# A change to a kernel

A Trainium2 kernel in raw Bass. Each change is traced through the code before it is run; then its result is given, and at the end why.

## The inputs

From the reference program:

~~~python
D_MODEL = 1024
BATCH = 1
SEQ = 512
DEPTH = 2
DEC_BATCH = 1
DEC_SEQ = 2048
PAST_LEN = 128
H_A = 6
HEAD_A = 64
A_W = H_A * HEAD_A
LORA_W = 64
LORA_A = 64
DECAY_SCALE = math.exp(-0.5)
H_B = 6
D_NOPE = 64
D_ROPE = 32
D_QK = D_NOPE + D_ROPE
D_V = 64
B_W = H_B * D_V
Q_RANK = 192
KV_RANK = 128
ROPE_THETA = 10000.0
Q_BLOCK = 128
C_GROUPS = 4
C_W = 256
C_GW = C_W // C_GROUPS
CHUNK = 128
D_MIX = A_W + B_W + C_W
CONV_W = 3
A_CONV_COLS = 3 * A_W + 2 * LORA_W + 2 * LORA_A
IN_COLS = A_CONV_COLS + A_W + Q_RANK + KV_RANK + D_ROPE + B_W + 3 * C_W
NORM_EPS = 1e-6
GN_EPS = 64e-5
kernel_name = "hybrid_rwkv7_mla_gmlp_encoder"
_drawn_inputs = setup_inputs
def setup_inputs(seed: int = 0) -> dict:
    key = jax.random.key(seed)
    ks = jax.random.split(key, 32)
    n = lambda i, shape: jax.random.normal(ks[i], shape, jnp.float32)
    D = D_MODEL
    conv_base = jnp.array([0.25, 1.0, 0.25], jnp.float32)[None, :, None]
    return {
        'x_prompt': n(0, (BATCH, SEQ, D)),
        'x_sample': n(1, (DEC_BATCH, DEC_SEQ, D)),
        'c_prompt': n(2, (BATCH, D)),
        'c_sample': n(3, (DEC_BATCH, D)),
        'norm_w': 1.0 + 0.02 * n(4, (DEPTH, D)),
        'ada_w': n(5, (DEPTH, D, 3 * D)) * (0.5 * D ** -0.5),
        'ada_b': 0.1 * n(6, (DEPTH, 3 * D)),
        'w_in': n(7, (DEPTH, D, IN_COLS)) * D ** -0.5,
        'conv_a': conv_base + 0.1 * n(8, (DEPTH, CONV_W, A_CONV_COLS)),
        'decay_w0': 0.5 * n(9, (DEPTH, 2, A_W)),
        'decay_up': n(10, (DEPTH, 2, LORA_W, A_W)) * (0.5 * LORA_W ** -0.5),
        'iclr_a0': 0.5 * n(11, (DEPTH, 2, A_W)),
        'iclr_up': n(12, (DEPTH, 2, LORA_A, A_W)) * (0.5 * LORA_A ** -0.5),
        'k_k': 0.85 + 0.05 * n(13, (DEPTH, A_W)),
        'k_a': 1.0 + 0.05 * n(14, (DEPTH, A_W)),
        'r_k': 0.1 * n(15, (DEPTH, H_A, HEAD_A)),
        'gn_w': 1.0 + 0.02 * n(16, (DEPTH, A_W)),
        'gn_b': 0.02 * n(17, (DEPTH, A_W)),
        'q_norm_w': 1.0 + 0.02 * n(18, (DEPTH, Q_RANK)),
        'w_uq': n(19, (DEPTH, Q_RANK, H_B * D_QK)) * Q_RANK ** -0.5,
        'kv_norm_w': 1.0 + 0.02 * n(20, (DEPTH, KV_RANK)),
        'w_ukv': n(21, (DEPTH, KV_RANK, H_B * (D_NOPE + D_V))) * KV_RANK ** -0.5,
        'qk_q_norm_w': 1.0 + 0.02 * n(22, (DEPTH, D_QK)),
        'qk_k_norm_w': 1.0 + 0.02 * n(23, (DEPTH, D_QK)),
        'sgu_ln_w': 1.0 + 0.02 * n(24, (DEPTH, C_W)),
        'sgu_ln_b': 0.02 * n(25, (DEPTH, C_W)),
        'w_s': n(26, (DEPTH, C_GROUPS, CHUNK, CHUNK)) * (0.5 * CHUNK ** -0.5),
        'b_s': 1.0 + 0.1 * n(27, (DEPTH, C_GROUPS, CHUNK)),
        'w_out': n(28, (DEPTH, D_MIX, D)) * D_MIX ** -0.5,
    }
def setup_inputs(seed=0):
    import zlib
    import numpy as np
    out = dict(_drawn_inputs(seed))
    spreads = {}
    factors = {'norm_w': 3.784,
     'decay_up': 3.206,
     'k_k': 200.0,
     'k_a': 3.819,
     'gn_w': 187.608,
     'gn_b': 190.743,
     'q_norm_w': 26.461,
     'w_uq': 3.477,
     'kv_norm_w': 29.683,
     'qk_q_norm_w': 29.965,
     'qk_k_norm_w': 27.729,
     'sgu_ln_w': 52.528,
     'sgu_ln_b': 48.112,
     'b_s': 12.842}
    for name, (base, spread) in spreads.items():
        noise = np.random.default_rng([zlib.crc32(name.encode()), seed]).standard_normal(out[name].shape)
        drawn = base * np.exp(spread * noise) if base else spread * noise
        out[name] = __import__('jax').numpy.asarray(drawn.astype(out[name].dtype))
    for name, factor in factors.items():
        out[name] = (out[name] * factor).astype(out[name].dtype)
    return out
~~~

## The kernel

This version passes the check below. Parts that the changes do not touch are left out, as marked.

~~~python
import itertools
import math
from contextlib import ExitStack, contextmanager
import numpy as np
import concourse.bass as bass
from concourse import mybir
F32 = mybir.dt.float32
ALU = mybir.AluOpType
ACT = mybir.ActivationFunctionType
AX = mybir.AxisListType
P = 128
D = 1024
KD = D // P
T0, T1 = 512, 2048
T = T0 + T1
G = 512
NG = T // G
TPG = G // P
NT = T // P
LAYERS = 2
HA, DH = 6, 64
BA = HA * DH // P
CH = 64
NCONV = 11
# ... lines 25 to 27 left out
HB, DQK, DN, DR, DV = 6, 96, 64, 32, 64
# ... lines 29 to 31 left out
SUB = 32
C_NORM, C_CONV, C_W0, C_A0, C_KK, C_KA, C_RK, C_GNW, C_GNB, C_QN, C_KVN, C_BS, C_QKW, C_ADAB, C_ALL = np.cumsum(
    [0, 8, 33, 6, 6, 3, 3, 3, 3, 3, 2, 1, 4, 2, 16]).tolist()
R_ADAB, R_QKW, R_LNW, R_LNB, R_ALL = np.cumsum([0, 3 * D, 2 * DQK, CW, CW]).tolist()
K_ID, K_BD, K_MA, K_KX, K_LV, K_RST, K_HS, K_HT, K_ALL = np.cumsum(
# ... lines 37 to 39 left out
        self.order, self.at, self.n, self.banks, self.base = [], {}, {"act": 0, "dve": 0}, banks, base
    def add(self, label, engine):
        self.n[engine] += 1
        self.at[label] = len(self.order)
# ... lines 44 to 55 left out
def stage(nc, names):
    with ExitStack() as ctx:
        sems = [ctx.enter_context(nc.semaphore(f"{n}_{next(STAGES)}")) for n in names.split()]
        with nc.Block() as block:
            yield (block, *sems)
        for s in sems:
            nc.sync.sem_clear(s)
        nc.all_engine_barrier()
# ... lines 64 to 72 left out
def build(nc, d):
    ctx = ExitStack()
    with ctx:
        def sb(name, shape, c=ctx):
            return c.enter_context(nc.sbuf_tensor(name, shape, F32))
        ps = ctx.enter_context(nc.psum_tensor("ps", [P, 8, 512], F32))
        kc = sb("kc", [P, K_ALL])
        cols = [sb(f"col{l}", [P, C_ALL]) for l in range(LAYERS)]
        sg = sb("sg", [P, KD, 2])
        amod = sb("amod", [P, 2, 2, KD])
        eps = sb("eps", [P, 4])
        ident = kc[:, K_ID:K_ID + P]
        sems = [dict(nc=nc, d=d, ps=ps, kc=kc, col=cols[l], amod=amod, eps=eps, ident=ident) for l in range(LAYERS)]
        wt_in = ctx.enter_context(nc.semaphore("wt_in"))
        late_in = ctx.enter_context(nc.semaphore("late_in"))
        for l in range(LAYERS):
            with nc.sbuf_tensor(f"w_tokens{l}", [P, KD, WT], F32) as wt:
                with nc.sbuf_tensor(f"w_features{l}", [P, KD, WF], F32) as wf:
                    feature_projection(l, wf, wt, wt_in, cols, sg, **sems[l])
                token_projection(l, wt, wt_in, **sems[l])
            rwkv_scan(l, **sems[l])
            with ExitStack() as weights:
                late = [weights.enter_context(nc.sbuf_tensor(f"{n}{l}", shape, F32))
# ... lines 96 to 107 stand in the diff
    bias = lambda n: col[:, C_ADAB + n * KD:C_ADAB + (n + 1) * KD].unsqueeze(1).to_broadcast([P, 2, KD])
    v.tensor_tensor(amod[:, :, 0, :], made[:, :, KD:2 * KD], bias(1), ALU.add).then_inc(summed, 1)
    v.wait_ge(summed, 1)
    v.scalar_tensor_tensor(amod[:, :, 0, :], amod[:, :, 0, :], 1.0, col[:, C_NORM:C_NORM + KD].unsqueeze(1).to_broadcast([P, 2, KD]),
                           ALU.add, ALU.mult).then_inc(summed, 1)
    v.tensor_tensor(amod[:, :, 1, :], made[:, :, 0:KD], bias(0), ALU.add).then_inc(summed, 1)
def feature_projection(l, wf, wt, wt_in, cols, sg, nc, d, ps, kc, col, amod, eps, ident):
    NS, NO = 4, 4
    blocks = list(range(NFB))
    uses = Uses()
    order = []
    for g in range(NG):
        if g == 0:
            order += [("h", 0, k) for k in range(KD)]
        for m in blocks:
# ... lines 123 to 126 left out
            order.append(("gate", 0, 0))
    for u in order:
# ... lines 129 to 135 stand in the diff
        return G + 1 if g == NG - 1 else G
    with ExitStack() as ctx:
        def sb(name, shape):
            return ctx.enter_context(nc.sbuf_tensor(f"feat{l}_" + name, shape, F32))
        x = sb("x", [P, TPG, D])
# ... lines 141 to 145 left out
        ss = sb("ss", [P, 3, TPG])
        squares = sb("squares", [P, D])
# ... lines 148 to 157 stand in the diff
            def emptied(eng, u):
                name, n = uses.emptied(u)
                eng.wait_ge(out_of[name], n)
            @block.sync
            def _(sp):
                def load_x(g):
                    if g:
                        sp.wait_ge(filled, uses.ready(("h", g - 1, KD - 1)))
                    sp.dma_start(x[:, :, :], (d["x"] if l == 0 else d["xs"])[g * G:(g + 1) * G, :].rearrange("(j p) n -> p j n", p=P)).then_inc(x_in, 16)
                def store_conv(g, m):
                    n = NCONV * g + m
                    sp.wait_ge(conv, n + 1)
                    sp.dma_start(d["zf"][m * P:(m + 1) * P, g * G + 1:g * G + 1 + width(g)], co[n % NO][:, 0:width(g)]).then_inc(o_sent[n % NO], 16)
                def store_gate(g, m):
                    n = BA * g + m
                    emptied(sp, ("f", g, NCONV + m))
                    sp.dma_start(d["zf"][(NCONV + m) * P:(NCONV + m + 1) * P, g * G + 2:g * G + 2 + G], go[n % 2][:, :]).then_inc(g_sent[n % 2], 16)
                load_x(0)
                if l == 0:
# ... lines 177 to 183 stand in the diff
                    sp.wait_ge(made, 1)
                sp.dma_start(ada_g, d["ada_w"][:, l * KD:(l + 1) * KD, 2 * D:3 * D]).then_inc(ada_g_in, 16)
                for g in range(NG):
# ... lines 187 to 194 left out
                    if g == 0:
                        sp.wait_ge(gate_s, 1)
                        emptied(sp, ("gate", 0, 0))
                        for c in range(2):
                            sp.dma_start(d["gate"][:, 512 * c:512 * (c + 1)], gr[64 * c:64 * c + 2, :]).then_inc(gate_sent, 16)
                        sp.wait_ge(filled, uses.ready(("gate", 0, 0)))
                        sp.dma_start(wt[:, :, :], d["w_t"][:, l * KD:(l + 1) * KD, :]).then_inc(wt_in, 16)
                sp.wait_ge(gate_sent, 32)
# ... lines 203 to 238 left out
            def _(a):
# ... lines 240 to 247 left out
                def middle(g, m):
# ... lines 249 to 252 left out
                    a.activation(co[n % NO][:, 0:width(g)], z[n % NS][:, 1:1 + width(g)], ACT.Copy,
                                 scale=col[:, C_CONV + NCONV + m:C_CONV + NCONV + m + 1]).then_inc(centre, 1)
                if l == 0:
                    a.dma_start(ct[:, :, :], d["c"]).then_inc(c_in, 16)
                    for n in range(LAYERS):
                        a.dma_start(cols[n][:, :], d["cols"][n * P:(n + 1) * P, :]).then_inc(c_in, 16)
                    a.dma_start(kc[:, :], d["consts"]).then_inc(consts_in, 16)
                for c in range(2):
                    n0 = R_ADAB + 2 * D + 512 * c
                    a.dma_start(gb[64 * c:64 * c + 2, :], d["rows"][l:l + 1, n0:n0 + 512].to_broadcast([2, 512])).then_inc(bias_in, 16)
                if l == 0:
# ... lines 264 to 269 stand in the diff
                        b = ps[:, uses.bank(("f", g, m)), :]
                        if m < NCONV:
# ... lines 272 to 275 left out
                            a.activation(z[n % NS][:, 2:G + 2], b, ACT.Copy).then_inc(act_out, 1)
                        else:
# ... lines 278 to 280 left out
                            a.activation(go[n % 2][:, :], b, ACT.Copy).then_inc(act_out, 1)
# ... lines 282 to 286 left out
            def _(v):
# ... lines 288 to 299 left out
                def side_taps(g, m):
                    n = NCONV * g + m
                    out, src, w = co[n % NO], z[n % NS], width(g)
                    before, after = (col[:, C_CONV + t * NCONV + m:C_CONV + t * NCONV + m + 1] for t in (0, 2))
                    v.wait_ge(centre, n + 1)
                    if g == T0 // G:
                        v.scalar_tensor_tensor(out[:, 0:1], src[:, 0:1], before, out[:, 0:1], ALU.mult, ALU.add)
                        v.scalar_tensor_tensor(out[:, 2:w], src[:, 2:w], before, out[:, 2:w], ALU.mult, ALU.add).then_inc(tapped, 1)
                        v.wait_ge(tapped, n + 1)
                        v.scalar_tensor_tensor(out[:, 1:w], src[:, 3:w + 2], after, out[:, 1:w], ALU.mult, ALU.add).then_inc(conv, 1)
                    else:
                        v.scalar_tensor_tensor(out[:, 0:w], src[:, 0:w], before, out[:, 0:w], ALU.mult, ALU.add).then_inc(tapped, 1)
                        v.wait_ge(tapped, n + 1)
                        v.scalar_tensor_tensor(out[:, 0:w], src[:, 2:w + 2], after, out[:, 0:w], ALU.mult, ALU.add).then_inc(conv, 1)
                v.memset(carry[:, 0, :, :], 0.0).then_inc(zeroed, 1)
                if l == 0:
                    v.memset(eps[:, 0:3], -0.5).then_inc(setd, 1)
                    v.memset(eps[:, 3:4], 1.0).then_inc(setd, 1)
                normalise(0)
# ... lines 319 to 324 stand in the diff
                    modulate(0, k)
                for g in range(NG):
                    for m in blocks:
# ... lines 328 to 333 left out
                    if g == 0:
                        u = ("gate", 0, 0)
                        v.wait_ge(bias_in, 32)
                        v.wait_ge(filled, uses.ready(u))
                        for c in range(2):
                            rows = slice(64 * c, 64 * c + 2)
                            v.tensor_tensor(gr[rows, :], ps[rows, uses.bank(u), :], gb[rows, :], ALU.add).then_inc(dve_out if c else gate_s, 1)
            @block.tensor
            def _(pe):
                if l == 0:
                    pe.wait_ge(consts_in, 16)
                for u in order:
# ... lines 346 to 349 left out
                    if l == 0 and u == ("h", 0, BANK_M):
                        pe.wait_ge(silu, 1)
                        for n in range(KD):
# ... lines 353 to 358 stand in the diff
                        if i == 0:
                            pe.wait_ge(normed, TPG * (g + 1))
                        for j in range(TPG):
                            last = pe.transpose(b[:, j * P:(j + 1) * P], x[:, j, i * P:(i + 1) * P], ident)
                    elif name == "gate":
                        pe.wait_ge(ada_g_in, 16)
                        for k in range(KD):
                            for c in range(2):
                                last = pe.matmul(b[64 * c:64 * c + 2, :], sg[:, k, :], ada_g[:, k, 512 * c:512 * (c + 1)], start=(k == 0), stop=(k == KD - 1))
# ... lines 368 to 375 left out
                    last.then_inc(filled, 1)
def token_projection(l, wt, wt_in, nc, d, ps, kc, col, amod, eps, ident):
    NC8 = G // CH
    NB, NH = 3, 3
    HALF = (slice(0, CH), slice(CH, P))
# ... lines 381 to 384 left out
    tiles = Uses(4, 0)
# ... lines 386 to 411 left out
    with ExitStack() as ctx:
        def sb(name, shape):
            return ctx.enter_context(nc.sbuf_tensor(f"prep{l}_" + name, shape, F32))
# ... lines 415 to 426 left out
        sg = sb("sg", [P, BA, G])
# ... lines 428 to 430 left out
        sc = sb("sc", [P, BA, 4, G])
# ... lines 432 to 434 left out
        Z = sb("Z", [NP, SUB, 2 * SUB])
        prod = sb("prod", [NP, 2 * 256])
        with stage(nc, "up h_in0 h_in1 h_in2 rk_in0 rk_in1 val_in low_in ga_in z_filled z_out piece_sent0 piece_sent1 piece_sent2 "
# ... lines 438 to 444 left out
            def half(tensor, e):
# ... lines 446 to 455 left out
                    return sp.dma_start(tile_, d["zf"][m0 * P:m1 * P, g * G + 2:g * G + 2 + G].rearrange("(m p) t -> p m t", p=P))
# ... lines 457 to 557 left out
            def _(a):
# ... lines 559 to 570 left out
                def powers(g, e):
                    a.wait_ge(decayed, 2 * g + e + 1)
                    at = 1 if e == 0 else 0
                    a.activation(pw[:, :, :, at:at + CH], ip[:, :, :].rearrange("p m (c t) -> p m c t", t=CH), ACT.Exp, scale=-DECAY).then_inc(inverse, 1)
                    a.activation(ip[:, :, :], ip[:, :, :], ACT.Exp, scale=DECAY).then_inc(inverse, 1)
                def blocks_out(g, e):
                    if g:
                        a.wait_ge(l_sent, 16 * 2 * TPG * g)
                    for pair in range(2):
# ... lines 580 to 582 left out
                        for n in range(P // SUB):
                            rows = slice(SUB * n, SUB * (n + 1))
# ... lines 585 to 647 left out
            def _(pe):
# ... lines 649 to 669 left out
                def blocks(g, e):
                    pe.wait_ge(scaled_out, 2 * g + e + 1)
                    for pair in range(2):
# ... lines 673 to 675 left out
                        for j in range(2):
                            for m in range(BA):
                                for p in range(2):
                                    t0 = (2 * pair + j) * P + CH * p
                                    for o in range(2):
                                        c0 = CH * (BA * j + m)
                                        rows, cols_ = sc[HALF[o], m, 0, t0:t0 + CH], sc[HALF[o], m, 2, t0:t0 + CH]
                                        if e:
                                            rows, cols_ = cols_, rows
# ... lines 685 to 729 left out
            def _(v):
# ... lines 731 to 745 left out
                def direction(g, e):
                    at, before = (1, 0) if e == 0 else (0, 1)
# ... lines 748 to 770 left out
                def solve(g):
# ... lines 772 to 777 left out
                    flat = Z[:, :, :].rearrange("p i c -> p (i c)")
# ... lines 779 to 798 left out
                for g in range(NG):
# ... lines 800 to 808 left out
                    for m in range(BA):
                        u = ("bonus", g, m)
                        v.wait_ge(filled, uses.ready(u))
                        v.tensor_tensor(val[:, m, :], ps[:, uses.bank(u), :], val[:, m, :], ALU.mult).then_inc(dve_out, 1)
                    decay_sums(g, 0)
                    for m in range(BA):
                        u = ("inv", g, m)
                        v.wait_ge(filled, uses.ready(u))
                        v.tensor_tensor(kk[:, m, :], ps[:, uses.bank(u), :], kk[:, m, :], ALU.mult).then_inc(dve_out, 1)
                    v.wait_ge(dve_out, 2 * BA * (g + 1))
                    direction(g, 0)
                    v.wait_ge(silu, g + 1)
                    for m in range(BA):
                        last = v.scalar_tensor_tensor(val[:, m, :], val[:, m, :], col[:, C_GNB + m:C_GNB + m + 1], ga[:, m, :], ALU.add, ALU.mult)
# ... lines 823 to 826 left out
                    direction(g, 1)
                solve(NG - 1)
# ... lines 829 to 835 stand in the diff
    def fresh(q, e):
        return q in ((0, T0 // P) if e == 0 else (0, T1 // P))
# ... lines 838 to 841 left out
    def step(q):
        nxt = q + 1
        more = nxt < NT
        T = [[("T", nxt, m)] if more else [] for m in range(BA)]
        A = [[("A", nxt, m)] if more else [] for m in range(BA)]
        ys, xts = solve(nxt) if more else ([], [])
# ... lines 848 to 856 left out
    last_q = NT - 1
# ... lines 858 to 863 left out
    at, emptied_by, bank_of, bank_before = {}, {}, {}, {}
# ... lines 865 to 868 left out
        at[u], emptied_by[u] = n, (eng, counts[eng])
# ... lines 870 to 877 left out
    with ExitStack() as ctx:
        def sb(name, shape):
            return ctx.enter_context(nc.sbuf_tensor(f"scan{l}_" + name, shape, F32))
        src = [sb(f"src{n}", [P, 2, BA, 4, P]) for n in range(3)]
        vf = [sb(f"vf{n}", [P, 2, BA, P]) for n in range(2)]
        pend = [sb(f"pend{n}", [P, 2, BA, 2]) for n in range(3)]
# ... lines 884 to 890 left out
        xc = [sb(f"xc{n}", [P, 2, 2, HA * SUB]) for n in range(2)]
# ... lines 892 to 896 left out
        S = [sb(f"S{n}", [P, 2, BA, CH]) for n in range(4)]
# ... lines 898 to 911 left out
        sq = work[:, 0:NH2 * DQK].rearrange("p (h f) -> p h f", f=DQK)
        rt = work[:, 0:2 * NH2 * DR].rearrange("p (n h f) -> p n h f", n=2, h=NH2)
# ... lines 914 to 924 stand in the diff
            def wait_for(eng, *label):
                name, n = emptied_by[label]
                eng.wait_ge(emptied[name], n)
            def wait_pe(eng, *label):
# ... lines 929 to 940 stand in the diff
                            t0 = tile(q, e) * P + CH * p
# ... lines 942 to 948 stand in the diff
                    sp.dma_start(rope[:, q % 2, :], d["rope"][rows, :]).then_inc(z_in[q % 2], 16)
# ... lines 950 to 956 left out
                def store_out(q):
                    wait_for(sp, "O", q)
                    for s in range(2):
                        for p in range(2):
                            e = p ^ s
# ... lines 962 to 974 stand in the diff
                        if q:
                            wait_pe(sp, "R", q - 1, 1)
                            sp.wait_ge(pend_m, q)
# ... lines 978 to 984 stand in the diff
                        load_z(q + 2)
# ... lines 986 to 990 left out
                sp.wait_ge(qk_sent, 16 * NT)
# ... lines 992 to 998 stand in the diff
                        for s in range(2):
                            at_mask = K_KX + (2 * kind + s) * CH
                            mask = kc[:, at_mask:at_mask + CH].rearrange("p (n c) -> p n c", c=SUB).unsqueeze(1).to_broadcast([P, HA, CH // SUB, SUB])
                            block_ = xc[q % 2][:, kind, s, :].rearrange("p (h c) -> p h c", c=SUB).unsqueeze(2).to_broadcast([P, HA, CH // SUB, SUB])
                            p.tensor_tensor(tensor[q % 2][:, s, :, :].rearrange("p h (n c) -> p h n c", c=SUB), block_, mask, ALU.mult).then_inc(spread, 1)
                def between_blocks(q):
                    wait_for(p, "A", q, BA - 1)
                    for s in range(2):
                        if q:
                            wait_pe(p, "Y", q - 1, s)
# ... lines 1009 to 1015 stand in the diff
                        for e in range(2):
                            last = p.tensor_copy(pends[q % 2][:, s, e, :], pend[q % 3][:, e, :, s ^ e])
                    last.then_inc(pend_m, 1)
                def weighted_tables(q):
# ... lines 1020 to 1022 left out
                    for n in range(2):
                        angle = rope[:, q % 2, n * DR:(n + 1) * DR].unsqueeze(1).unsqueeze(1).to_broadcast([P, 2, HB, DR])
                        last = p.tensor_tensor(tw[:, n, :, :, :], wr[:, n, :, :].unsqueeze(2).to_broadcast([P, 2, HB, DR]), angle, ALU.mult)
# ... lines 1026 to 1031 left out
                def head_roots(q):
                    p.wait_ge(summed, q + 1)
# ... lines 1034 to 1041 left out
                turned = wr[:, 0, :, :].rearrange("p s (x f) -> p s x f", x=2)
# ... lines 1043 to 1055 left out
            def _(a):
# ... lines 1057 to 1065 left out
                for u in order:
# ... lines 1067 to 1125 left out
                    elif name == "QK":
                        (n,) = rest
                        a.activation(qT[:, HB * n:HB * (n + 1), :].rearrange("p (k h) t -> p k (h t)", k=2), pair(u, 3 * P)[0:DQK, :, :], ACT.Copy,
                                     scale=col[0:DQK, C_QKW + n:C_QKW + n + 1]).then_inc(act_out, 1)
            @block.vector
            def _(v):
# ... lines 1132 to 1142 left out
                part = qk[:, :, DN:DQK]
                turned = part.rearrange("p h (x f) -> p h x f", x=2)[:, :, ::-1, :]
                def scale_heads(q):
                    v.wait_ge(roots, 2 * q + 2)
                    ch.link(v.tensor_tensor(qk[:, :, :], qk[:, :, :], sn[:, 0, :].unsqueeze(2).to_broadcast([P, NH2, DQK]), ALU.mult))
# ... lines 1148 to 1156 left out
                for u in order:
# ... lines 1158 to 1180 left out
                    elif name == "S":
# ... lines 1182 to 1199 left out
                        scaled.then_inc(dve_out, 1)
                    elif name == "O":
# ... lines 1202 to 1206 left out
                                                   ps[:, bank_of[u] + s, 0:HA * CH].rearrange("p (o m i) -> p o m i", o=2, i=CH),
                                                   o1[:, s, :, :].rearrange("p (o m) i -> p o m i", o=2), ALU.add)
# ... lines 1209 to 1219 stand in the diff
            @block.tensor
            def _(pe):
                pe.wait_ge(zeroed, 3)
                for u in order:
                    name, q, *rest = u
# ... lines 1225 to 1228 left out
                    b = ps[:, b0, :]
                    x, t, mt = src[q % 3], tok[q % 2], mats[q % 2]
# ... lines 1231 to 1237 stand in the diff
                    elif name == "A":
                        (m,) = rest
                        for kind in (2, 3):
                            for e in range(2):
                                for p in range(2):
                                    c0 = 256 * (p ^ e) + 128 * (kind - 2)
                                    for o in range(2):
                                        last = pe.matmul(ps[HALF[p], b0 + o, c0:c0 + 128], x[HALF[o], e, m, kind, HALF[p]],
                                                         x[HALF[o], e, m, 0:2, HALF[p]], start=True, stop=True)
                    elif name == "Y":
                        (s,) = rest
                        pe.wait_ge(masked, 2 * q + s + 1)
                        pe.wait_ge(spread, 4 * (q + 1))
# ... lines 1251 to 1335 left out
def mla_attention(l, late, late_in, nc, d, ps, kc, col, amod, eps, ident):
# ... lines 1337 to 1341 left out
    NS = len(slots)
# ... lines 1343 to 1352 left out
    due, at = [], 0
# ... lines 1354 to 1370 left out
    with ExitStack() as ctx:
        def sb(name, shape):
            return ctx.enter_context(nc.sbuf_tensor(f"att{l}_" + name, shape, F32))
# ... lines 1374 to 1384 left out
        sums = sb("sums", [P, 2, GROUPS, TPG, 2])
# ... lines 1386 to 1395 left out
        bank = lambda b: ps[:, b, :].rearrange("p (j c) -> p j c", c=P)
        with stage(nc, "in0 in1 first_in v_in0 v_in1 scored maxed exps turned act_t dve_t summed o_out o_turned normed sent0 sent1 zeroed chain") as (
                block, in0, in1, first_in, v_in0, v_in1, scored, maxed, exps, turned, act_t, dve_t, summed, o_out, o_turned, normed, sent0, sent1, zeroed, chain):
            arrived, v_in, sent = (in0, in1), (v_in0, v_in1), (sent0, sent1)
# ... lines 1400 to 1580 left out
def out_projection(l, late, late_in, cols, sg, nc, d, ps, kc, col, amod, eps, ident):
# ... lines 1582 to 1597 left out
    with ExitStack() as ctx:
        def sb(name, shape):
            return ctx.enter_context(nc.sbuf_tensor(f"fin{l}_" + name, shape, F32))
        R4 = range(TPG)
        gate = sb("gate", [P, 2, D])
# ... lines 1603 to 1605 left out
        x = [sb(f"x{j}", [P, D]) for j in R4]
# ... lines 1607 to 1609 left out
        tmp = sb("tmp", [P, 2, G])
        st = sb("st", [P, TPG, 8])
# ... lines 1612 to 1624 stand in the diff
            def wait_for(eng, label):
                name, n = uses.emptied(label)
# ... lines 1627 to 1629 left out
            @block.sync
            def _(sp):
                def load(n):
                    b = n % TPG
                    rows = slice(n * P, (n + 1) * P)
                    sp.dma_start(oa[b][:, 0, :], d["oa"][rows, :]).then_inc(arrived[b], 16)
                    sp.dma_start(oa[b][:, 1, :], d["oa"][T + n * P:T + (n + 1) * P, :]).then_inc(arrived[b], 16)
                    sp.dma_start(z[b][:, :], d["zt"][rows, Z_GB:WT]).then_inc(arrived[b], 16)
                    sp.dma_start(ob[b][:, :], d["ob"][rows, :]).then_inc(rest[b], 16)
                    sp.dma_start(x[b][:, :], residual_of[rows, :]).then_inc(rest[b], 16)
# ... lines 1640 to 1644 left out
                for s in range(2):
                    sp.dma_start(gate[:, s, :], d["gate"][s:s + 1, :].to_broadcast([P, D])).then_inc(gate_in, 16)
                for n in range(1, TPG):
                    load(n)
                for n in range(NT):
# ... lines 1650 to 1654 left out
                    sp.dma_start(result_to[n * P:(n + 1) * P, :], x[b][:, :]).then_inc(sent[b], 16)
                    if n + TPG < NT:
# ... lines 1657 to 1663 stand in the diff
            def _(a):
                def turned_out(u):
                    name, n = u
                    b0, nb = (3, 3) if name == "yb" else (6, 2)
                    a.wait_ge(filled, uses.ready(u))
                    a.activation(yT[n % TPG][:, b0:b0 + nb, :].rearrange("p b t -> p (b t)"), ps[:, uses.bank(u), 0:nb * P], ACT.Copy).then_inc(act_out, 1)
                for n in range(NT):
                    b, k = here(n)
                    a.wait_ge(arrived[b], 48 * k)
                    a.activation(z[b][:, 0:BW], z[b][:, 0:BW], ACT.Silu)
                    a.activation(z[b][:, GC_:GC_ + CW], z[b][:, GC_:GC_ + CW], ACT.Silu).then_inc(silu, 1)
                    a.wait_ge(cent, n + 1)
                    a.activation(oa[b][:, 1, :], oa[b][:, 0, :], ACT.Square, scale=DH ** -0.5).then_inc(squared, 1)
# ... lines 1677 to 1691 left out
            def _(v):
# ... lines 1693 to 1761 left out
                for n in range(NT):
# ... lines 1763 to 1772 left out
                        normalise(n + 1)
                        turn_a(n + 1)
# ... lines 1775 to 1780 stand in the diff
                def bank_free(u):
                    f = uses.former(u)
# ... lines 1783 to 1790 left out
                for u in order:
# ... lines 1792 to 1800 left out
                    elif name == "p":
                        wait_for(pe, ("ya", n))
                        wait_for(pe, ("yc", n))
                        last = product(n, c[0], b, KD // 2 if c[0] and n + 1 < NT else 0, KD)
                        if more and c[0] == 0 and 0 <= n - FIRST < KD:
# ... lines 1806 to 1814 stand in the diff
                        pe.wait_ge(ready, n + 1)
                        for m in range(nb):
                            last = pe.transpose(b[:, m * P:(m + 1) * P], turn[:, first + m * P:first + (m + 1) * P], ident)
                    last.then_inc(filled, 1)
def shape_constants():
# ... lines 1820 to 1824 left out
    half, j, i = a // CH, a % CH, np.arange(CH)[None, :]
    same = j // SUB == i // SUB
# ... lines 1827 to 1844 left out
def kernel(**i):
# ... lines 1846 to 1857 left out
    col = np.concatenate([cols(a["norm_w"]), cols(a["conv_a"]), cols(a["decay_w0"]),
                          cols(a["iclr_a0"]), cols(a["k_k"]), cols(a["k_a"]), cols(a["r_k"]), cols(a["gn_w"]),
                          cols(a["gn_b"]), cols(qn), cols(a["kv_norm_w"]), cols(a["b_s"]), qkw, cols(a["ada_b"][:, 0:2 * D])], axis=2)
    rows = np.concatenate([a["ada_b"], a["qk_q_norm_w"], a["qk_k_norm_w"],
# ... lines 1862 to 1888 left out
~~~

## The check

Each version is built for the chip and then run in the instruction-level simulator with its race detector on. The run must end, and the outputs must be finite and agree with the reference within bounds. A version can fail by a data race, a semaphore race, a deadlock, NaN or inf, wrong values, a read of memory that it has not written, or a refusal by the build. The simulator fills memory that was never written with NaN and refuses most reads of bytes that still belong to an earlier tile.

## Change 1, to the kernel above

~~~diff
--- before.py
+++ after.py
@@ -96,12 +96,18 @@
                         for n, shape in (("w_out", [P, KD, D]), ("w_gating", [P, CG, P]), ("ln", [P, 2, CW]))]
                 mla_attention(l, late, late_in, **sems[l])
                 out_projection(l, late, late_in, cols, sg, **sems[l])
-BANK_M = 7
-def modulation_products(pe, ps, piece, sg, n):
-    for m in range(2):
-        at = 4 * n + 2 * m
-        for k in range(KD):
-            last = pe.matmul(ps[:, BANK_M, at:at + 2], piece[:, k, m * P:(m + 1) * P], sg[:, k, :], start=(k == 0), stop=(k == KD - 1))
+BANK_M = 6
+def modulation_products(pe, ps, ada, sg, k):
+    for b in range(2):
+        for c in range(2):
+            at = 512 * (2 * b + c)
+            last = pe.matmul(ps[64 * c:64 * c + 2, BANK_M + b, :], sg[:, k, :], ada[:, at:at + 512], start=(k == 0), stop=(k == KD - 1))
+    return last
+def modulation_turned(pe, ps, rows, ident):
+    for m in range(2 * KD):
+        c, at = m // 4 % 2, 512 * (m // 8) + P * (m % 4)
+        half = slice(64 * c, 64 * c + 2)
+        last = pe.transpose(ps[:, BANK_M, 2 * m:2 * m + 2], rows[half, at:at + P], ident[half, 64 * c:64 * c + 2])
     return last
 def modulation_columns(v, ps, col, amod, summed):
     made = ps[:, BANK_M, 0:4 * KD].rearrange("p (m s) -> p s m", s=2)
@@ -129,7 +135,7 @@
         uses.add(u, "act" if u[0] == "f" else "dve")
     NA = 5
     flat = wt[:, :, :].rearrange("p k n -> p (k n)")
-    ada = [flat[:, 2 * D * n:2 * D * (n + 1)].rearrange("p (k c) -> p k c", k=KD) for n in range(NA)]
+    ada = [flat[:, 2 * D * n:2 * D * (n + 1)] for n in range(NA)]
     ada_g = flat[:, 0:KD * D].rearrange("p (k n) -> p k n", k=KD)
     parts = [(0, 1), (1, 2), (2, 4), (4, 8), (8, NFB)]
     def width(g):
@@ -148,10 +154,11 @@
         ct = sb("ct", [P, KD, 2])
         gb = sb("gb", [P, 512])
         gr = sb("gr", [P, 512])
+        mrows = sb("mrows", [P, 2 * 512]) if l == 0 else None
         with stage(nc, "x_in zeroed square_sums roots normed filled act_out dve_out edges centre tapped conv kept0 kept1 o0 o1 o2 o3 g0 g1 "
-                       "c_in consts_in bias_in setd silu part0 part1 part2 part3 part4 used made amod_s ada_g_in gate_s gate_sent wf0 wf1 wf2 wf3 wf4") as (
+                       "c_in consts_in bias_in setd silu part0 part1 part2 part3 part4 used made rows_s turned amod_s ada_g_in gate_s gate_sent wf0 wf1 wf2 wf3 wf4") as (
                 block, x_in, zeroed, square_sums, roots, normed, filled, act_out, dve_out, edges, centre, tapped, conv, kept0, kept1, o0, o1, o2, o3, g0, g1,
-                c_in, consts_in, bias_in, setd, silu, part0, part1, part2, part3, part4, used, made, amod_s, ada_g_in, gate_s, gate_sent, wf0, wf1, wf2, wf3, wf4):
+                c_in, consts_in, bias_in, setd, silu, part0, part1, part2, part3, part4, used, made, rows_s, turned, amod_s, ada_g_in, gate_s, gate_sent, wf0, wf1, wf2, wf3, wf4):
             out_of = {"act": act_out, "dve": dve_out}
             kept, o_sent, g_sent = (kept0, kept1), (o0, o1, o2, o3), (g0, g1)
             part, wf_in = (part0, part1, part2, part3, part4), (wf0, wf1, wf2, wf3, wf4)
@@ -177,7 +184,7 @@
                     for n in range(KD):
                         if n >= NA:
                             sp.wait_ge(used, n - NA + 1)
-                        sp.dma_start(ada[n % NA], d["ada_w"][:, 0:KD, 2 * P * n:2 * P * (n + 1)]).then_inc(part[n % NA], 16)
+                        sp.dma_start(ada[n % NA], d["ada_w"][:, n, 0:2 * D]).then_inc(part[n % NA], 16)
                 for n, (m0, m1) in enumerate(parts):
                     sp.dma_start(wf[:, :, m0 * P:m1 * P], d["w_f"][:, l * KD:(l + 1) * KD, m0 * P:m1 * P]).then_inc(wf_in[n], 16)
                 if l == 0:
@@ -264,6 +271,10 @@
                     a.wait_ge(c_in, 16 * (1 + LAYERS))
                     a.activation(sg[:, :, :], ct[:, :, :], ACT.Silu).then_inc(silu, 1)
                 square(0)
+                if l == 0:
+                    a.wait_ge(made, 1)
+                    for b in range(2):
+                        a.activation(mrows[64:66, 512 * b:512 * (b + 1)], ps[64:66, BANK_M + b, :], ACT.Copy).then_inc(rows_s, 1)
                 for g in range(NG):
                     for m in blocks:
                         a.wait_ge(filled, uses.ready(("f", g, m)))
@@ -319,6 +330,9 @@
                 if l == 0:
                     v.wait_ge(c_in, 16 * (1 + LAYERS))
                     v.wait_ge(made, 1)
+                    for b in range(2):
+                        v.tensor_copy(mrows[0:2, 512 * b:512 * (b + 1)], ps[0:2, BANK_M + b, :]).then_inc(rows_s, 1)
+                    v.wait_ge(turned, 1)
                     modulation_columns(v, ps, col, amod, amod_s)
                     v.wait_ge(amod_s, 3)
                 for k in range(KD):
@@ -353,6 +367,8 @@
                             pe.wait_ge(part[n % NA], 16 * (n // NA + 1))
                             last = modulation_products(pe, ps, ada[n % NA], sg, n)
                             last.then_inc(made if n == KD - 1 else used, 1)
+                        pe.wait_ge(rows_s, 4)
+                        modulation_turned(pe, ps, mrows, ident).then_inc(turned, 1)
                         pe.wait_ge(amod_s, 3)
                     b = ps[:, uses.bank(u), :]
                     if name == "h":
@@ -829,7 +845,7 @@
 def rwkv_scan(l, nc, d, ps, kc, col, amod, eps, ident):
     NH2 = 2 * HB
     HALF = (slice(0, CH), slice(CH, P))
-    ARRIVALS = 16 * 14
+    ROWS, BLOCKS = 16 * 4, 16 * 10
     heads = [(o, m) for o in range(2) for m in range(BA)]
     def tile(q, e):
         return q if e == 0 else NT - 1 - q
@@ -914,11 +930,11 @@
         qT = work[0:DQK, :].rearrange("p (h t) -> p h t", t=P)
         def pair(u, n):
             return ps[:, bank_of[u]:bank_of[u] + 2, 0:n]
-        with stage(nc, "zeroed loaded in0 in1 in2 z_in0 z_in1 filled act_out dve_out spread masked pend_m "
+        with stage(nc, "zeroed loaded rows_in0 rows_in1 rows_in2 blocks_in0 blocks_in1 z_in0 z_in1 filled act_out dve_out spread masked pend_m "
                        "o_sent0 o_sent1 chain va_sent qk_sent c_sums c_roots rope_keys squared tables weighted summed roots rotated") as (
-                block, zeroed, loaded, in0, in1, in2, z_in0, z_in1, filled, act_out, dve_out, spread, masked, pend_m,
+                block, zeroed, loaded, rows_in0, rows_in1, rows_in2, blocks_in0, blocks_in1, z_in0, z_in1, filled, act_out, dve_out, spread, masked, pend_m,
                 o_sent0, o_sent1, chain, va_sent, qk_sent, c_sums, c_roots, rope_keys, squared, tables, weighted, summed, roots, rotated):
-            arrived = (in0, in1, in2)
+            rows_in, blocks_in = (rows_in0, rows_in1, rows_in2), (blocks_in0, blocks_in1)
             z_in = (z_in0, z_in1)
             o_sent = (o_sent0, o_sent1)
             emptied = {"act": act_out, "dve": dve_out}
@@ -929,12 +945,13 @@
                 eng.wait_ge(filled, at[label] + 1)
             @block.sync
             def _(sp):
-                def load(q):
+                def load_rows(q):
+                    toks = [slice(tile(q, e) * P, (tile(q, e) + 1) * P) for e in range(2)]
                     for e in range(2):
-                        toks = slice(tile(q, e) * P, (tile(q, e) + 1) * P)
-                        sp.dma_start(src[q % 3][:, e, :, :, :].rearrange("p m k t -> p (m k) t"), d["sc"][e * P:(e + 1) * P, :, toks]).then_inc(arrived[q % 3], 16)
-                        sp.dma_start(vf[q % 2][:, e, :, :], d["zf"][2 * BA * P:3 * BA * P, tile(q, e) * P + 2:tile(q, e) * P + P + 2].rearrange("(m p) t -> p m t", p=P)).then_inc(arrived[q % 3], 16)
-                        sp.dma_start(pend[q % 3][:, e, :, :], d["pe"][e * BA * P:(e + 1) * BA * P, tile(q, e) * 2:tile(q, e) * 2 + 2].rearrange("(m p) t -> p m t", p=P)).then_inc(arrived[q % 3], 16)
+                        sp.dma_start(src[q % 3][:, e, :, :, :].rearrange("p m k t -> p (m k) t"), d["sc"][e * P:(e + 1) * P, :, toks[e]]).then_inc(rows_in[q % 3], 16)
+                    for e in range(2):
+                        sp.dma_start(vf[q % 2][:, e, :, :], d["zf"][2 * BA * P:3 * BA * P, tile(q, e) * P + 2:tile(q, e) * P + P + 2].rearrange("(m p) t -> p m t", p=P)).then_inc(rows_in[q % 3], 16)
+                def load_blocks(q):
                     for s in range(2):
                         for p in range(2):
                             e = p ^ s
@@ -942,7 +959,9 @@
                             for kind in range(2):
                                 rows = ((kind * 2 + e) * NG + t0 // G) * BA * (G // SUB)
                                 blocks = d["xi"][rows:rows + BA * (G // SUB), :].rearrange("(q n) (i c) -> (n i) q c", q=BA, i=SUB)
-                                sp.dma_start(xc[q % 2][HALF[p], kind, s, :].rearrange("p (q c) -> p q c", q=BA), blocks[t0 % G:t0 % G + CH, :, :]).then_inc(arrived[q % 3], 16)
+                                sp.dma_start(xc[q % 2][HALF[p], kind, s, :].rearrange("p (q c) -> p q c", q=BA), blocks[t0 % G:t0 % G + CH, :, :]).then_inc(blocks_in[q % 2], 16)
+                    for e in range(2):
+                        sp.dma_start(pend[q % 3][:, e, :, :], d["pe"][e * BA * P:(e + 1) * BA * P, tile(q, e) * 2:tile(q, e) * 2 + 2].rearrange("(m p) t -> p m t", p=P)).then_inc(blocks_in[q % 2], 16)
                 def load_z(q):
                     rows = slice(q * P, (q + 1) * P)
                     sp.dma_start(zb[:, q % 2, :], d["zt"][rows, 0:Z_GB]).then_inc(z_in[q % 2], 16)
@@ -962,13 +981,15 @@
                             row = e * T + tile(q, e) * P + CH * p
                             sp.dma_start(d["oa"][row:row + CH, :], out[q % 2][HALF[p], s, :]).then_inc(o_sent[q % 2], 16)
                 load_z(0)
-                load(0)
+                load_rows(0)
+                load_blocks(0)
                 sp.dma_start(wuq[:, :, :], d["w_uq"][:, l * 2:(l + 1) * 2, :]).then_inc(loaded, 16)
                 sp.dma_start(wkv[:, :], d["w_ukv"][l * P:(l + 1) * P, :]).then_inc(loaded, 16)
                 for side in range(2):
                     w0 = R_QKW + side * DQK + DN
                     sp.dma_start(wr[:, 0, side, :], d["rows"][l:l + 1, w0:w0 + DR].to_broadcast([P, DR])).then_inc(loaded, 16)
-                load(1)
+                load_rows(1)
+                load_blocks(1)
                 load_z(1)
                 for q in range(NT):
                     if q + 2 < NT:
@@ -978,7 +999,8 @@
                         else:
                             wait_pe(sp, "A", 0, BA - 1)
                         sp.wait_ge(spread, 4 * q + 4)
-                        load(q + 2)
+                        load_rows(q + 2)
+                        load_blocks(q + 2)
                     store_values(q)
                     if q + 2 < NT:
                         sp.wait_ge(rotated, q + 1)
@@ -992,7 +1014,7 @@
             @block.gpsimd
             def _(p):
                 def spread_blocks(q):
-                    p.wait_ge(arrived[q % 3], ARRIVALS * (q // 3 + 1))
+                    p.wait_ge(blocks_in[q % 2], BLOCKS * (q // 2 + 1))
                     if q >= 2:
                         wait_pe(p, "W1", q - 2)
                     for kind, tensor in ((1, XT), (0, X)):
@@ -1009,7 +1031,7 @@
                         p.tensor_tensor(LT[s][:, :, :], mats[q % 2][:, :, s, 0, :],
                                         kc[:, K_LV:K_LV + CH].unsqueeze(1).to_broadcast([P, HA, CH]), ALU.mult).then_inc(masked, 1)
                 def order_pend(q):
-                    p.wait_ge(arrived[q % 3], ARRIVALS * (q // 3 + 1))
+                    p.wait_ge(blocks_in[q % 2], BLOCKS * (q // 2 + 1))
                     if q >= 2:
                         wait_for(p, "S", q - 2, 1)
                     for s in range(2):
@@ -1209,11 +1231,11 @@
                         last.then_inc(dve_out, 1)
                     if name == "U" and rest == [0]:
                         head_sums(q)
-                    if name == "S" and rest == [0]:
-                        scale_heads(q)
                     if name == "A" and q and rest == [2]:
+                        scale_heads(q - 1)
                         rotate(q - 1)
                     if u == ("U", last_q, 1):
+                        scale_heads(last_q)
                         rotate(last_q)
                     if name == "XT" and rest == [1]:
                         shared_keys(q)
@@ -1231,7 +1253,7 @@
                     if name == "T":
                         (m,) = rest
                         if m == 0:
-                            pe.wait_ge(arrived[q % 3], ARRIVALS * (q // 3 + 1))
+                            pe.wait_ge(rows_in[q % 3], ROWS * (q // 3 + 1))
                         for e in range(2):
                             for n, block_ in enumerate((x[:, e, m, 0, :], vf[q % 2][:, e, m, :], x[:, e, m, 2, :], x[:, e, m, 3, :])):
                                 last = pe.transpose(ps[:, b0 + e, n * P:(n + 1) * P], block_, ident)
@@ -1612,13 +1634,14 @@
         sm = sb("sm", [P, TPG, 3, HA])
         rv = sb("rv", [P, 2, TPG])
         more = l + 1 < LAYERS
-        ada = sb("ada", [P, KD, KD, 2 * P]) if more else None
-        FIRST = 10
+        ada = sb("ada", [P, KD, 2 * D]) if more else None
+        mrows = sb("mrows", [P, 2 * 512]) if more else None
+        FIRST = 9
         with stage(nc, "in0 in1 in2 in3 rest0 rest1 rest2 rest3 gate_in gates silu yb_s filled act_out dve_out stats rsv lnd yc_s cent squared vars rsn ya_s added chain sent0 sent1 sent2 sent3 "
-                       "a0 a1 a2 a3 a4 a5 a6 a7 made amod_s") as (
+                       "a0 a1 a2 a3 a4 a5 a6 a7 made rows_s turned amod_s") as (
                 block, in0, in1, in2, in3, rest0, rest1, rest2, rest3, gate_in, gates, silu, yb_s, filled, act_out, dve_out, stats, rsv, lnd, yc_s, cent,
                 squared, vars_, rsn, ya_s, added, chain, sent0, sent1, sent2, sent3,
-                a0, a1, a2, a3, a4, a5, a6, a7, made, amod_s):
+                a0, a1, a2, a3, a4, a5, a6, a7, made, rows_s, turned, amod_s):
             arrived, rest, sent = (in0, in1, in2, in3), (rest0, rest1, rest2, rest3), (sent0, sent1, sent2, sent3)
             ada_in = (a0, a1, a2, a3, a4, a5, a6, a7)
             emptied = {"act": act_out, "dve": dve_out}
@@ -1657,7 +1680,7 @@
                         sp.wait_ge(sent[b], 16 * k)
                         load(n + TPG)
                     if more and n < KD:
-                        sp.dma_start(ada[:, n, :, :], d["ada_w"][:, (l + 1) * KD:(l + 2) * KD, 2 * P * n:2 * P * (n + 1)]).then_inc(ada_in[n], 16)
+                        sp.dma_start(ada[:, n, :], d["ada_w"][:, (l + 1) * KD + n, 0:2 * D]).then_inc(ada_in[n], 16)
                 for b in R4:
                     sp.wait_ge(sent[b], 16 * NG)
             @block.scalar
@@ -1775,6 +1798,11 @@
                     residual(n, 1)
                     if more and n == FIRST + KD - 1:
                         v.wait_ge(made, 1)
+                        for b in range(2):
+                            v.tensor_copy(mrows[0:2, 512 * b:512 * (b + 1)], ps[0:2, BANK_M + b, :]).then_inc(rows_s, 1)
+                            v.tensor_copy(mrows[64:66, 512 * b:512 * (b + 1)], ps[64:66, BANK_M + b, :]).then_inc(rows_s, 1)
+                    if more and n == FIRST + KD:
+                        v.wait_ge(turned, 1)
                         modulation_columns(v, ps, cols[l + 1], amod, amod_s)
             @block.tensor
             def _(pe):
@@ -1806,9 +1834,14 @@
                             last.then_inc(filled, 1)
                             k = n - FIRST
                             pe.wait_ge(ada_in[k], 16)
-                            last = modulation_products(pe, ps, ada[:, k, :, :], sg, k)
+                            last = modulation_products(pe, ps, ada[:, k, :], sg, k)
                             if k == KD - 1:
                                 last.then_inc(made, 1)
+                            continue
+                        if more and c[0] == 0 and n == FIRST + KD:
+                            last.then_inc(filled, 1)
+                            pe.wait_ge(rows_s, 4)
+                            modulation_turned(pe, ps, mrows, ident).then_inc(turned, 1)
                             continue
                     else:
                         turn, first, nb, ready = {"yb": (ob[j], 0, 3, yb_s), "ya": (oa[j][:, 0, :], 0, 3, ya_s), "yc": (z[j], V_, 2, yc_s)}[name]
~~~

### Trace

1. Hunks in order.
- `BANK_M` goes 7 to 6. `modulation_products` now writes `ps[64c:64c+2, 6+b, :]`, and `modulation_turned` is new.
- `ada` becomes five flat pieces of 2048 columns.
- `mrows` and the semaphores `rows_s` and `turned` are added.
- The `ada_w` load takes contraction slice n.
- ACT and DVE copy two halves each, and PE transposes.
- Scan: `arrived` splits into `rows_in` (three) and `blocks_in` (two), `load` splits, and `scale_heads` moves.
- Out projection: the same modulation scheme, with `FIRST = 9`, `mrows` and `turned`.

2. Is the product the same sum? Formerly `piece[:, k, ...]` was stationary and `sg[:, k, :]` moving. Now `sg[:, k, :]` is stationary [128, 2] and `ada[:, at:at+512]` moving [128, 512]. The output is [2, 512], one full bank at two partitions. Pieces are `d["ada_w"][:, n, 0:2 * D]` with n = 0..7 as contraction slices, and `start=(k == 0)`, `stop=(k == KD - 1)` match.

3. Four groups stay open across k. Do their starts clear each other? Banks 6 and 7 each hold one at partitions 0:2 and one at 64:66. The Trainium skill's PSUM page puts the clear at bank × 32-partition quadrant. Quadrants 0 and 2 differ, so the second start in bank 6 leaves the first alone.

4. Column mapping of `modulation_turned`. Column chunk m lies in 512-block m//4 = 2b+c, so c = m//4 % 2 and b = m//8. m=0 reads row half 0, column 0. m=5 reads half 64 at 128, which is global column 640. m=15 reads half 64 at 512+384, which is global 1536+384 = 1920 = 15·128. The output pair 2m:2m+2 fits `"p (m s) -> p s m"`, with shift in 0:KD and scale in KD:2KD, as before. `ident[64:66, 64:66]` is a 2×2 identity on the partitions of its input.

5. Feature stage, PSUM. PE makes the products at `("h", 0, BANK_M)`, now k=6. The earlier sequence used k=7 with bank 7, so units 0..5 hold banks 0..5, and 6 and 7 are not yet used. The `made` increment sits on the last matmul of n=7. ACT reads partitions 64:66 and DVE 0:2 of the same banks; these are different quadrants, which may be accessed together. Four increments give `rows_s` 4, and PE waits for 4 before transposing into bank 6. DVE waits for `turned`, reads bank 6 in `modulation_columns`, and its third increment (`amod_s` 3) releases PE for h 6. Bank 7 was read before `rows_s` reached 4. The reuse is closed by `pe.wait_ge(amod_s, 3)`.

6. Can ACT's new wait for `made` lock? It stands after `square(0)` and the Silu that raises `silu`. PE needs `silu`, the pieces, and `normed` from `normalise(0)`. The pieces need `used`, raised by PE: n=5 waits for 1, n=7 for 3. `part[5 % 5]` is waited for at 32. None of the printed lines needs a later ACT instruction. The helper bodies of `square` and `normalise` are left out.

7. Bounds of `ada`: `NA` = 5 pieces × 2048 = 10240 elements. WT is IN_COLS 3296 less 14·128 = 1504, so flat holds 12032. `ada_g` overwrites this region only after `made`; `mrows` lies elsewhere. `mrows` adds 4 KiB in two stages, and neither total can be formed from the printed allocations.

8. The sixteen transposes switch row halves: m=0..3 use partitions 0:2, m=4..7 use 64:66, all into bank 6. Is this two row tiles into one bank × quadrant? The TensorE-write rule on the skill's PSUM page makes concurrent writes from different row tiles a collision, and one or two columns a silent error. m=3 and m=4 are adjacent with no wait, and each writes two columns on 128 partitions. They name disjoint columns and do not add to each other, and PE issues in order. Whether the simulator counts two in-order TensorE writes as a conflict is not shown. This stays a real exposure.

9. Out projection, order. PE adds slice k = n−9 at p(n,0), n = 9..16. Loads of slice n are issued at n = 0..7 and waited for through `ada_in[k]`. `made` rises at n=16. DVE waits at n=16 after `residual(16, 1)` and copies four pieces. PE waits `rows_s` 4 in p(17,0), having first done `last.then_inc(filled, 1)`. DVE waits `turned` after `residual(17, 1)`. With NT = 20, n=17 exists, and p(16,1) normally precedes p(17,0). The PE order list is left out.

10. Out projection, banks. Products now stay in banks 6 and 7 from n=9 to 17. Does the rotation leave bank 6 alone? The `Uses` construction there is among the lines left out and is unchanged, so the second reserved bank cannot be confirmed. No failure can be derived.

11. Scan counts. `load_rows` issues 2 + 2 transfers, 64 = `ROWS`. `load_blocks` issues 8 + 2, 160 = `BLOCKS`. Waits: q=0 64/160; q=3 on `rows_in[0]` is 128; q=2 on `blocks_in[0]` is 320; q=19 on `blocks_in[1]` is 160·10 = 1600, from ten loads.

12. Can q+2 increments satisfy a wait of q? `load_blocks(q + 2)` follows `sp.wait_ge(spread, 4 * q + 4)`, and `spread_blocks(q)` starts after `blocks_in` reached q's full count. So all of q's increments have landed before q+2 is issued. `pend[(q+2) % 3]` is the buffer of q−1, covered by `pend_m` ≥ q. Rows: `load_rows(q + 3)` comes at trip q+1, after `R` of q, which follows the T wait of q on PE.

13. Who reads what? T reads `src` and `vf`, under `rows_in`. A reads `src` later on PE. GpSimd reads `xc` and `pend`, under `blocks_in`. A leftover `arrived` in an omitted unchanged line is not visible.

14. `scale_heads(q - 1)` now runs directly before `rotate(q - 1)`, with `scale_heads(last_q)` before the last. Every q from 0 to 19 is scaled once. The `roots` wait, 2(q−1)+2, comes later than before and after A's bank was emptied, so a GpSimd wait on A is already served. Rotation was already at this point, so its read of scaled heads keeps its order.

15. No printed line yields a certain failure. The riskiest new access is the bank 6 reuse: the feature stage closes it with `pe.wait_ge(rows_s, 4)` and `pe.wait_ge(amod_s, 3)`. The remaining exposures are the out projection's unseen rotation and the row-tile switch. The forecast is a pass, with a PSUM conflict the likeliest alternative.

Verdict before the run: it passes the check (chance of passing: 66 in 100).

### Result

The version failed with a data race.

~~~text
PsumBankConflict: PSUM bank conflict (core 0): PE WRITE(ps) and the earlier PE WRITE(ps) both use PSUM bank 6, partitions 0-31, and nothing orders them: the earlier instruction is PE instruction #60 and engine PE is only synchronized with PE instructions through #56. PSUM collision: two Tensor Engine matmuls from different row tiles (stationary operands at SBUF partitions 0 and 64, tiling mode 32x128) write the same PSUM bank quadrant (partitions 0-127 and 0-127) without ordering. The PE array runs different row tiles of one tiling mode concurrently; on trn2 this is NRT error 1004 (PSUM_COLLISION) at 4 or more fp32 columns per matmul and silently wrong sums at 1-2 columns.
Prior Instruction I-1454 :  PE Matmult out=[dt.float32@ps_set+3078:[[4096, 128], [1, 2]]] in=[dt.float32@kc_set:[[2002, 2], [1, 2]], dt.float32@feat0_mrows_set+384:[[1024, 2], [1, 128]]] start_tensor_calc=True stop_tensor_calc=True is_transpose=True tile_size=(32, 128) tile_position=(0, 0) 
Current Instruction I-1455 :  PE Matmult out=[dt.float32@ps_set+3080:[[4096, 128], [1, 2]]] in=[dt.float32@kc_set+128192:[[2002, 2], [1, 2]], dt.float32@feat0_mrows_set+65536:[[1024, 2], [1, 128]]] start_tensor_calc=True stop_tensor_calc=True is_transpose=True tile_size=(32, 128) tile_position=(64, 0) 
~~~

## Trying a fix

Step 8 found this: PSUM bank 6 takes the m=3 transpose (column 3078, row tile 0), then m=4 (3080, row tile 64), PE #60 still unordered. This repair orders the row-tile switch; the shared `modulation_turned` cures the out projection's identical call too.

~~~diff
--- before.py
+++ after.py
@@ -104,10 +104,14 @@
             last = pe.matmul(ps[64 * c:64 * c + 2, BANK_M + b, :], sg[:, k, :], ada[:, at:at + 512], start=(k == 0), stop=(k == KD - 1))
     return last
-def modulation_turned(pe, ps, rows, ident):
-    for m in range(2 * KD):
-        c, at = m // 4 % 2, 512 * (m // 8) + P * (m % 4)
+def modulation_turned(pe, ps, rows, ident, turned):
+    for c in range(2):
+        if c:
+            pe.wait_ge(turned, 1)
         half = slice(64 * c, 64 * c + 2)
-        last = pe.transpose(ps[:, BANK_M, 2 * m:2 * m + 2], rows[half, at:at + P], ident[half, 64 * c:64 * c + 2])
-    return last
+        for m in range(2 * KD):
+            if m // 4 % 2 == c:
+                at = 512 * (m // 8) + P * (m % 4)
+                last = pe.transpose(ps[:, BANK_M, 2 * m:2 * m + 2], rows[half, at:at + P], ident[half, 64 * c:64 * c + 2])
+        last.then_inc(turned, 1)
 def modulation_columns(v, ps, col, amod, summed):
     made = ps[:, BANK_M, 0:4 * KD].rearrange("p (m s) -> p s m", s=2)
@@ -333,5 +337,5 @@
                     for b in range(2):
                         v.tensor_copy(mrows[0:2, 512 * b:512 * (b + 1)], ps[0:2, BANK_M + b, :]).then_inc(rows_s, 1)
-                    v.wait_ge(turned, 1)
+                    v.wait_ge(turned, 2)
                     modulation_columns(v, ps, col, amod, amod_s)
                     v.wait_ge(amod_s, 3)
@@ -369,5 +373,5 @@
                             last.then_inc(made if n == KD - 1 else used, 1)
                         pe.wait_ge(rows_s, 4)
-                        modulation_turned(pe, ps, mrows, ident).then_inc(turned, 1)
+                        modulation_turned(pe, ps, mrows, ident, turned)
                         pe.wait_ge(amod_s, 3)
                     b = ps[:, uses.bank(u), :]
@@ -1803,5 +1807,5 @@
                             v.tensor_copy(mrows[64:66, 512 * b:512 * (b + 1)], ps[64:66, BANK_M + b, :]).then_inc(rows_s, 1)
                     if more and n == FIRST + KD:
-                        v.wait_ge(turned, 1)
+                        v.wait_ge(turned, 2)
                         modulation_columns(v, ps, cols[l + 1], amod, amod_s)
             @block.tensor
@@ -1842,5 +1846,5 @@
                             last.then_inc(filled, 1)
                             pe.wait_ge(rows_s, 4)
-                            modulation_turned(pe, ps, mrows, ident).then_inc(turned, 1)
+                            modulation_turned(pe, ps, mrows, ident, turned)
                             continue
                     else:
~~~

Eight transposes from partitions 0:2 finish and raise `turned` to 1 before the eight from 64:66 start, so one switch remains and it is ordered. DVE waits for 2 in both stages; the wait on PE needs only earlier PE work, so it cannot lock. Columns and sums are unchanged. The main remaining risk is a fault hidden so far, above all the out projection's unseen use of bank 6, or the scan's split loads. Chance of passing: 72 in 100.

The patched version passed the check.

The run confirms that ordering the one remaining switch per call removes the collision in the simulator; the patched version was not run on a chip. The patch cures the fault and keeps the row-wise products. It gives up the overlap of the two groups of eight transposes, which the added wait on `turned` keeps apart. The out projection's call is mended by the same function, but no run tested it alone.

## Why change 1 failed

The deciding rule is on the Trainium skill's PSUM page: different row tiles must not write one bank × quadrant at the same time, and software has to order them. Queue order on PE does not do so. Before the change every modulation product contracted over all 128 partitions, so no switch of row tile existed among them.

A chip would be exposed too: the message and that page report silently wrong sums, without an error, at one or two columns. That was not run here.

The trace in hindsight. Step 8 reached the exact pair, "m=3 and m=4 are adjacent with no wait", and named the rule, then weighed against it that "PE issues in order" and that the columns are disjoint. Neither protects. The rule goes by bank × quadrant, not by address. The Trainium skill's TensorE page describes matmuls at different row positions running concurrently, about 4 ns apart, so issue and completion order can leave their writes overlapping. The slice `half = slice(64 * c, 64 * c + 2)` with the fixed `BANK_M` settled the case before the run.

Step 15's "No printed line yields a certain failure" is therefore false. So is its choice of the bank 6 reuse as the riskiest new access: that reuse is ordered in the feature stage, and the switch of row tile inside `modulation_turned` is not. Step 3 was right to accept the products: all of them contract over 128 partitions, so they differ in column tile only.

Step 12's closure of the rows covers `src` with its three slots but passes over `vf[q % 2]`, which has two. `load_rows(q + 2)` overwrites the slot that T of q reads, so that needed its own check. The patched version passed with the scan of change 1 untouched.

To carry over. When small-contraction matmuls or transposes take operands from different start partitions, list row tile, output bank and quadrants for each pair, adjacent or not, with no completion wait or explicit drain between them. Where writes from different row tiles of one tiling mode share a bank and a quadrant, they need a completion wait or an explicit drain between them, or to be moved to another bank or quadrant or to one row tile, even when their columns are disjoint.
